# A change to a kernel

A Trainium2 kernel in raw Bass. Each change is traced through the code before it is run; then its result is given, and at the end why.

## The inputs

From the reference program:

~~~python
D_MODEL = 1024
BATCH = 1
SEQ = 128
DEPTH = 2
DEC_BATCH = 1
DEC_SEQ = 256
PAST_LEN = 128
GRID_W = 64
N_MIXERS = 2
N_RWKV_LAYERS = (DEPTH + 1) // 2
N_NA_LAYERS = DEPTH // 2
HEAD_DIM = 64
N_HEADS = D_MODEL // HEAD_DIM
DECAY_LORA = 64
ICLR_LORA = 64
GATE_LORA = 128
WIN_ROWS = 8
WIN_COLS = 16
N_GROUPS = 4
EXPERTS_PER_GROUP = 4
N_EXPERTS = N_GROUPS * EXPERTS_PER_GROUP
TOP_K_IN_GROUP = 2
D_EXPERT = 256
N_MOD = 6
NORM_EPS = 1e-6
GN_EPS = 64e-5
ATTN_BLOCK = 128
kernel_name = 'bidir_rwkv7_natten_hmoe_step'
~~~

The reference program's inputs, by name, type and shape:

~~~text
x_prompt: float32 [1, 128, 1024]
x_sample: float32 [1, 256, 1024]
c: float32 [1, 1024]
state_rwkv: float32 [1, 1, 2, 16, 64, 64]
cache_na_k: float32 [1, 1, 128, 16, 64]
cache_na_v: float32 [1, 1, 128, 16, 64]
c_ctx: float32 [1024]
norm_mix: float32 [2, 1024]
norm_ffn: float32 [2, 1024]
ada_w: float32 [2, 1024, 6144]
ada_b: float32 [2, 6144]
rwkv_mu: float32 [1, 6, 1024]
rwkv_w_r: float32 [1, 1024, 1024]
rwkv_w_k: float32 [1, 1024, 1024]
rwkv_w_v: float32 [1, 1024, 1024]
rwkv_w_o: float32 [1, 1024, 1024]
rwkv_w0: float32 [1, 2, 1024]
rwkv_w1: float32 [1, 2, 1024, 64]
rwkv_w2: float32 [1, 2, 64, 1024]
rwkv_a0: float32 [1, 2, 1024]
rwkv_a1: float32 [1, 2, 1024, 64]
rwkv_a2: float32 [1, 2, 64, 1024]
rwkv_g1: float32 [1, 1024, 128]
rwkv_g2: float32 [1, 128, 1024]
rwkv_k_k: float32 [1, 1024]
rwkv_k_a: float32 [1, 1024]
rwkv_r_k: float32 [1, 16, 64]
rwkv_lnx_g: float32 [1, 1024]
rwkv_lnx_b: float32 [1, 1024]
na_w_qkv: float32 [1, 1024, 3072]
na_w_o: float32 [1, 1024, 1024]
na_rpb: float32 [1, 16, 15, 31]
moe_w_grp: float32 [2, 1024, 4]
moe_b_grp: float32 [2, 4]
moe_w_exp: float32 [2, 1024, 16]
moe_b_exp: float32 [2, 16]
moe_w1: float32 [2, 16, 1024, 256]
moe_w3: float32 [2, 16, 1024, 256]
moe_w2: float32 [2, 16, 256, 1024]
final_norm: float32 [1024]
~~~

## The kernel

This version passes the check below. Parts that the changes do not touch are left out, as marked.

~~~python
from contextlib import ExitStack
import numpy as np
import concourse.bass as bass
from concourse import mybir
F32 = mybir.dt.float32
BF16 = mybir.dt.bfloat16
I32 = mybir.dt.int32
ALU = mybir.AluOpType
ACT = mybir.ActivationFunctionType
AX = mybir.AxisListType
P = 128
D = 1024
DC = D // P
# ... lines 14 to 16 left out
H, HD = 16, 64
NS = 6
PIECE = 2048
NE, DE = 16, 256
# ... lines 21 to 33 left out
GRID, ROWS = 64, LAT // 64
WIN_C = 16
BIG = 1e30
V_NMIX, V_NFFN, V_FIN, V_C, V_CCTX, V_MU, V_KK, V_KA, V_RK = 0, 16, 32, 40, 48, 56, 104, 112, 120
# ... lines 38 to 40 left out
S_Y, S_PF, S_PB, S_AF, S_AB, S_R, S_K, S_V, S_NKK = range(9)
NSLAB = 9
def constants():
    s = np.arange(P)
    same = (s[:, None] // HD) == (s[None, :] // HD)
    out = {
        "c_ident": np.eye(P),
        "c_block": same * 1.0,
# ... lines 49 to 57 left out
    reset = np.ones((P, NT, P + 1))
# ... lines 59 to 74 left out
    out["c_lower"] = np.tile(np.tril(np.ones((16, 16)), -1).reshape(1, 256), (P, 1))
# ... lines 76 to 88 left out
    out["c_count"] = np.concatenate([np.tile(s, (P, 1)), s[:, None] + P * np.arange(2 * NT) + 1,
                                     np.tile(BT * np.arange(1.0, THRESHOLDS + 1), (P, 1)),
                                     np.tile([float(b) for pair in PAIR for b in pair] + [-1.0], (P, 1))], 1)
    return {k: np.ascontiguousarray(v, dtype=np.float32) for k, v in out.items()}
class Kernel:
    def __init__(self, nc, a, ctx):
# ... lines 95 to 102 left out
        self.ws = sb("ws", [P, 2 * 4864])
        self.ident = sb("ident", [P, P])
        self.mean = sb("mean", [P, 1])
        self.vec = sb("vec", [P, NV])
# ... lines 107 to 128 left out
        self.side = [self.slab[:, i, D:D + PIECE] for i in (S_PB, S_AF, S_K, S_V, S_NKK, S_PF)]
# ... lines 130 to 137 left out
    def sem(self, name):
        self.phase_sems.append(self.nc.alloc_semaphore(name=name))
        return self.phase_sems[-1]
# ... lines 141 to 148 left out
    def act3(self, s):
        return self.slab[:, s, 0:DC * T].rearrange("p (c t) -> p c t", c=DC)
# ... lines 151 to 156 left out
def add_pieces(k):
# ... lines 158 to 182 left out
    def experts(layer):
        return [block_piece(n, layer, b) for s, pair in enumerate(PAIR) if s != SIDE
                for n in ("moe_w1", "moe_w3", "moe_w2") for b in pair if b < NE]
# ... lines 186 to 196 left out
    slot, before = n % NS, n - NS
# ... lines 198 to 200 left out
        sem, value = k.used[before]
# ... lines 202 to 219 left out
def phase_inputs(k):
    nc, a = k.nc, k.a
    consts_in, vec_in, x_in = k.sem("consts_in"), k.sem("vec_in"), k.sem("x_in")
# ... lines 223 to 226 left out
    x3 = k.act3(S_Y)
# ... lines 228 to 232 left out
    def _(block):
# ... lines 234 to 243 left out
        def _(act):
            load_tokens(k, act, xt, x_in)
# ... lines 246 to 251 left out
            c2 = k.vec[:, V_C:V_C + 16].rearrange("p (s c) -> p c s", s=2)
# ... lines 253 to 263 left out
        def _(pe):
# ... lines 265 to 272 left out
            pe.wait_ge(x_in, 32)
# ... lines 274 to 280 left out
        def _(dve):
            dve.wait_ge(vec_t, 1)
            nc.vector.tensor_copy(k.vec[:], vp).then_inc(vec_ok, 1)
            dve.wait_ge(vec_ok, 1)
            nc.vector.tensor_scalar(k.omka[:], k.vec[:, V_KA:V_KA + 8], -1.0, 1.0, ALU.mult, ALU.add).then_inc(x_half, 1)
            mu = k.vec[:, V_MU:V_MU + 6 * DC]
# ... lines 287 to 297 left out
class Norm:
    ACT_PART, POOL_PART, DVE_PART = (0, 2, 4, 6), (1, 3, 5), (7,)
    SQ = 5000
    def __init__(self, k, name, x_slab, h_slab, tmp_slab, v_gain, mod_at, banks):
# ... lines 302 to 305 left out
        self.x, self.h, self.tmp = k.act3(x_slab), k.act3(h_slab), k.act3(tmp_slab)
        self.gain = k.vec[:, v_gain:v_gain + DC]
# ... lines 308 to 337 left out
    def take_root(self, act, sums):
        act.wait_ge(self.summed, sums)
        self.k.nc.scalar.activation(self.root, self.ms, ACT.Sqrt, bias=self.k.eps[:]).then_inc(self.rooted, 1)
# ... lines 341 to 349 left out
    def scale(self, dve):
# ... lines 351 to 357 left out
    def shift_act(self, act, part):
        act.wait_ge(self.gained, 1)
        for c in part:
            act.wait_ge(self.scaled, c + 1)
            for s, (t0, t1) in enumerate(((0, CTX), (CTX, T))):
                self.k.nc.scalar.activation(self.h[:, c, t0:t1], self.tmp[:, c, t0:t1], ACT.Identity,
                                            bias=self.k.mod[:, self.mod_at + c, s:s + 1], scale=self.gs[:, c, s:s + 1]).then_inc(self.moved, 1)
    def shift_on(self, eng, ops, part):
        eng.wait_ge(self.gained, 1)
        for c in part:
# ... lines 368 to 376 left out
def phase_ada(k):
# ... lines 378 to 384 left out
    squares = k.act3(S_AF)
    @k.block()
    def _(block):
# ... lines 388 to 425 left out
        def _(dve):
# ... lines 427 to 432 left out
            norm.scale(dve)
            dve.wait_ge(turned, 1)
            bias = k.vec[:, V_ADAB:V_ADAB + 16].rearrange("p (g t) -> p g t", g=4)
            nc.vector.tensor_tensor(k.mod[:, 0:16, :].rearrange("p (g t) s -> p g t s", g=4), acc,
                                    bias.unsqueeze(3).to_broadcast([P, 4, 4, 2]), ALU.add).then_inc(added, 1)
# ... lines 438 to 440 left out
def phase_rwkv_project(k):
# ... lines 442 to 447 left out
    h, both = k.act3(S_PF), k.act3(S_PB)
    MU = [0, 1, 4, 5, 2, 3]
    mix = [k.act3(i) for i in (S_AF, S_AB, S_Y, S_AF, S_AB, S_AF)]
    FREE = [0, 0, 0, 8, 9, 11]
    r3, k3, v3 = k.act3(S_R), k.act3(S_K), k.tok3(S_V)
# ... lines 453 to 464 left out
    def _(block):
        @block.vector
        def _(dve):
            add_sides(0, 4)
            dve.wait_ge(step, 6)
            for i, mu in enumerate(MU):
                for c in range(DC):
# ... lines 472 to 475 left out
                    nc.vector.scalar_tensor_tensor(mix[i][:, c, :], both[:, c, :], k.vec[:, V_MU + 8 * mu + c:V_MU + 8 * mu + c + 1],
# ... lines 477 to 578 left out
            nc.scalar.activation(k.sgate[:], bank(DC + 2)[:, 0:T], ACT.Sigmoid).then_inc(read_out, 1)
            prepare(5)
            o = DC + 3
            for c in range(DC):
                act.wait_ge(proj, o + 1)
                nc.scalar.copy(k3[:, c, :], bank(o)[:, 0:T]).then_inc(read_out, 1)
                o += 1
            for j in range(4):
                for n in range(NT):
                    act.wait_ge(proj, o + 1)
                    nc.scalar.copy(v3[:, n, 256 * j:256 * j + 256], bank(o)[:, 0:256]).then_inc(read_out, 1)
                    o += 1
            act.wait_ge(zero_out, 80)
            act.wait_ge(tables_in, 80)
RATES_T, RESET, NORMS, MIDS = 1024, 5888, 6280, 6432
STATE = (2048, 6912)
ADA = [(0, j) for j in range(4, 12)] + [(1, j) for j in range(12)]
ADA_SLOTS = (5, 0, 1, 2)
def load_ada(k, eng, i):
    n, half = divmod(i, 2)
    layer, j = ADA[n]
    src = k.a["ada_w"][layer].rearrange("(c p) n -> p c n", p=P)[:, 4 * half:4 * half + 4, 512 * j:512 * j + 512]
    eng.dma_start(k.ring[:, ADA_SLOTS[i % 4], :].rearrange("p (c n) -> p c n", c=4), src).then_inc(k.ada_in[i % 4], 16)
def phase_scan(k):
    nc = k.nc
    WORDS = 4864
    k.taken += 1 + NS
    def pair(name):
        return [k.sem(f"scan_{name}{d}") for d in range(2)]
    exp_ar, exp_kb, exp_rest, staged, rate_ok, first_ok, tmp_ok, rest_ok = (pair(n) for n in ("exp_ar", "exp_kb", "exp_rest", "staged", "rate_ok", "first_ok", "tmp_ok", "rest_ok"))
    a_done, a_ok, t_done, t_ok, x_done, x_ok, xt_done, xt_ok = (
        pair(n) for n in ("a_done", "a_ok", "t_done", "t_ok", "x_done", "x_ok", "xt_done", "xt_ok"))
    r_done, r_ok, u_done, u_ok, y_done, y_ok = (pair(n) for n in ("r_done", "r_ok", "u_done", "u_ok", "y_done", "y_ok"))
    half_done, half_ok, late_done, u_all = (pair(n) for n in ("half_done", "half_ok", "late_done", "u_all"))
    khat_ok, kt_done, kt_ok, s_done, s_copied, s_out, s_step, s_ok = (
        pair(n) for n in ("khat_ok", "kt_done", "kt_ok", "s_done", "s_copied", "s_out", "s_step", "s_ok"))
    band_ok, band_out, x_in = (pair(n) for n in ("band_ok", "band_out", "x_in"))
    small_in, solved, z_ok, z_out = (k.sem("scan_" + n) for n in ("small_in", "solved", "z_ok", "z_out"))
    LV = len(LEVELS)
    TILE = [(0, 0), (1, 2), (2, 1)]
    SPREAD = [(c, e) for c in range(2) for e in range(2)]
    def at(step, q, per, local):
        return q * per + (4 * per * step + local)
    ROUNDS = [(step, q) for step in range(3) for q in range(4)]
    LAST = ROUNDS[-1]
    def place(r, d):
        return ROUNDS[r][1], TILE[ROUNDS[r][0]][d], r % 2
    ada_mul, ada_ok, sel_done, sel_ok, mod_ok = (k.sem("scan_" + n) for n in ("ada_mul", "ada_ok", "sel_done", "sel_ok", "mod_ok"))
    MOD_PAIRS = len(ADA) // 2
    z_done, z_read, scanned, mid_ok, centred = (pair(n) for n in ("z_done", "z_read", "scanned", "mid_ok", "centred"))
    kk_scaled, kk_ready, kk_squared, kk_summed, kk_floored, kk_rooted, kk_inverse, cast_done, nkk_ok, state_turned, state_ok, edges_ok, edge_zero = (
# ... lines 630 to 636 stand in the diff
    rate_in = [k.ws[:, RATES_T + T * i:RATES_T + T * i + T] for i in range(2)]
    lora = k.slab[:, S_Y, 0:2 * D]
    reset = k.ws[:, RESET:RESET + NT * (P + 1)]
    norm2, norm, inverse = (k.ws[:, NORMS + 48 * i:NORMS + 48 * i + 48] for i in range(3))
    mid = [k.ws[:, MIDS + 24 * d:MIDS + 24 * d + 24] for d in range(2)]
    state = [k.ws[0:HD, at:at + D] for at in STATE]
    k3, kk, sq = k.act3(S_K), k.act3(S_NKK), k.act3(S_AF)
    sums = k.psum[:, 1, T:T + 48]
    def z_bank(d, i):
        return k.psum[:, 4 * d + 3 * (i % 2), 0:T]
    def norms_of(v, b):
        return v[:, 6 * BATCH[b][0]:6 * BATCH[b][1]]
    class Dir:
        def __init__(self, d):
            w = k.ws[:, WORDS * d:WORDS * (d + 1)]
            lent = k.ring[:, 3 + d, :]
            self.ars, self.kbs = [], []
            for x in (w, lent):
                self.ars.append(x[:, 0:512].rearrange("p (c g t) -> p c g t", c=2, g=2))
                self.kbs.append(x[:, 512:1024].rearrange("p (g c t) -> p g c t", g=2, c=2))
            self.tmp = lent[:, 1024:1280].rearrange("p (c t) -> p c t", c=2)
            self.rate = lent[:, 1280:1536].rearrange("p (c t) -> p c t", c=2)
            self.s = self.s_ctx = lent[:, 1536:1664].rearrange("p (c n) -> p c n", c=2)
            self.s0 = lent[:, 1664:1792].rearrange("p (c n) -> p c n", c=2)
            self.square = lent[0:64, 1792:2048].rearrange("p (i j) -> p i j", i=16)
            self.ak = w[:, 1024:2048].rearrange("p (e c g t) -> p e c g t", e=2, c=2, g=2)
            self.ab = w[:, 2048:3072].rearrange("p (e c g t) -> p e c g t", e=2, c=2, g=2)
            self.x = w[:, 3072:3584].rearrange("p (u t) -> p u t", u=4)
            self.kt = w[:, 3072:3584].rearrange("p (g c f) -> p g c f", g=2, c=2)
            self.xt = w[:, 3584:4096].rearrange("p (u t) -> p u t", u=4)
            self.t1 = w[:, 4096:4352].rearrange("p (u n) -> p u n", u=4)
            self.r = self.t1
            self.u = w[:, 4352:4608].rearrange("p (u n) -> p u n", u=4)
            self.band = lent[:, 1280:1536].rearrange("p (u n) -> p u n", u=4)
            self.v = w[:, 4608:4864].rearrange("p (c e n) -> p c e n", c=2, e=2)
            self.rows = w[:, 4096:4608]
            self.p = k.p4((S_PF, S_PB)[d])
            self.a = k.act3((S_AF, S_AB)[d])
            self.bank = 4 * d
            self.w_end = (k.epe, k.ep0)[d][:, d]
            self.w_mid = (k.ep0, k.epe)[d][:, d]
            self.late = slice(64, 128) if d == 0 else slice(0, 64)
            self.early = slice(0, 64) if d == 0 else slice(64, 128)
            spots = k.a["bands"][d].rearrange("(u n) -> u n", u=4)
            self.band_rows = [spots[:, 4160 * h:4160 * h + 4096].rearrange("u (s n) -> s u n", n=64) for h in range(2)]
            inverses = [k.a["inverses"][(i + d) % 2, d] for i in range(2)]
            self.z_rows = [z.rearrange("(u n) -> u n", u=4)[:, 0:P * P].rearrange("u (s t) -> s u t", t=P) for z in inverses]
        def halves(self, x, level):
            return x.rearrange("p u (b h m) -> p u b h m", h=2, m=1 << level)
    D2 = [Dir(0), Dir(1)]
    small, solution, solution_t = D2[0].square, D2[1].square, k.solution_t[:].rearrange("p (i j) -> p i j", i=16)
# ... lines 688 to 693 left out
    def _(block):
        @block.tensor
        def _(pe):
# ... lines 697 to 704 left out
            def pairs(b, odd, g, done):
                for c in range(2):
                    for e in range(2):
                        rows = slice(64 * e, 64 * e + 64)
# ... lines 709 to 712 left out
            def bands(r, part):
                odd = r % 2
                if part:
                    pe.wait_ge(band_half, r + 1)
                for d, b in enumerate(D2):
                    if part == 0:
                        pe.wait_ge(first_ok[d], 2 * r + 2)
                    for c in range(2):
                        for e in range(2):
                            h = (e + part) % 2
                            rows, toks = slice(64 * e, 64 * e + 64), slice(64 * h, 64 * h + 64)
# ... lines 724 to 726 left out
                last.then_inc((band_half, band_done)[part], 1)
            def modulate(m):
                for n in (2 * m, 2 * m + 1):
                    to_rows = slice(2, 34) if n % 2 == 0 else slice(0, 32)
# ... lines 731 to 744 left out
            def rates_in(lo, hi):
                for i in range(lo, hi):
# ... lines 747 to 750 left out
                    for d in range(2):
                        rows = slice(HD * d, HD * d + HD)
# ... lines 753 to 778 left out
            for part in range(2):
                bands(0, part)
# ... lines 781 to 798 left out
            for step, q in ROUNDS:
# ... lines 800 to 809 left out
                if r == 0:
                    for d in range(2):
                        pe.wait_ge(band_ok[d], 1)
                    for part in range(2):
                        bands(1, part)
                for d, b in enumerate(D2):
# ... lines 816 to 819 left out
                    if d == 1:
                        for n in range(2):
                            pe.wait_ge(band_ok[n], min(r + 2, len(ROUNDS)))
                    pairs(b, odd, 0, a_done[d])
                for i, l in enumerate(LEVELS):
                    for d, b in enumerate(D2):
                        if i == 0:
                            pe.wait_ge(x_in[d], 32 * r + 32)
# ... lines 828 to 830 left out
                        for u in range(4):
                            last = nc.tensor.matmul(k.psum[:, b.bank, 64 * u:64 * u + 64], b.ab[:, u // 2, u % 2, 0, :],
# ... lines 833 to 854 left out
                if step:
                    for d, b in enumerate(D2):
                        for c, e in SPREAD:
                            rows = slice(64 * e, 64 * e + 64)
# ... lines 859 to 871 left out
                def y_values(d):
# ... lines 873 to 875 left out
                    for c, e in SPREAD:
                        rows = slice(64 * e, 64 * e + 64)
                        nc.tensor.matmul(k.psum[rows, b.bank + 3 * e, P * c:P * c + P], b.v[:, c, e, :], b.ak[:, e, c, 1, :],
                                         start=c == 0, stop=False)
                def y_state(d):
                    b = D2[d]
                    for c, e in SPREAD:
                        rows = slice(64 * e, 64 * e + 64)
# ... lines 884 to 888 left out
                for u in range(4):
                    for d, b in enumerate(D2):
                        last = nc.tensor.matmul(k.psum[b.late, b.bank + 1, 64 * u:64 * u + 64], b.ab[b.early, u // 2, u % 2, 0, b.late],
# ... lines 892 to 918 left out
                if r + 2 < len(ROUNDS):
                    bands(r + 2, 0)
                for d, b in enumerate(D2):
                    for c, e in SPREAD:
                        rows = slice(64 * e, 64 * e + 64)
                        out = k.psum[rows, b.bank + 3 * e, P * c:P * c + P]
                        last = nc.tensor.matmul(out, b.u[:, 2 * e + c, :], b.ab[:, e, c, 1, :], start=False, stop=c == 1)
                    last.then_inc(y_done[d], 1)
                if r + 2 < len(ROUNDS):
# ... lines 928 to 931 left out
        def _(act):
            def exps(d, q, n, odd, which):
# ... lines 934 to 937 left out
                for i in which:
                    dst, sign = ((ar[:, :, 0, :], -1), (ar[:, :, 1, :], -1), (kb[:, 0, :, :], 1))[i]
                    nc.scalar.activation(dst, ins[i], ACT.Exp, scale=DECAY * (sign if d == 0 else -sign)).then_inc((exp_ar, exp_rest, exp_kb)[i][d], 1)
# ... lines 941 to 952 left out
            def sigmoids(lo, hi):
                for i in range(lo, hi):
                    kind, c = Z[i]
                    for d, b in enumerate(D2):
                        act.wait_ge(z_done[d], i + 1)
                        if kind == 0:
                            nc.scalar.activation(b.p[:, c, :, 1:P + 1], z_bank(d, i).rearrange("p (n t) -> p n t", n=NT), ACT.Sigmoid,
                                                 bias=k.vec[:, V_W0 + 8 * d + c:V_W0 + 8 * d + c + 1]).then_inc(z_read[d], 1)
                        else:
                            nc.scalar.activation(b.a[:, c, :], z_bank(d, i), ACT.Sigmoid,
                                                 bias=k.vec[:, V_A0 + 8 * d + c:V_A0 + 8 * d + c + 1]).then_inc(z_read[d], 1)
# ... lines 964 to 978 left out
            for d, b in enumerate(D2):
                act.wait_ge(centred[d], 3)
                nc.scalar.activation(k.ep0[:, d, :, :], b.p[:, :, :, 0], ACT.Exp, scale=DECAY).then_inc(edges_ok, 1)
                nc.scalar.activation(k.epe[:, d, :, :], b.p[:, :, :, P], ACT.Exp, scale=-DECAY).then_inc(edges_ok, 1)
# ... lines 983 to 987 left out
            for step, q in ROUNDS:
                odd = q % 2
                r = 4 * step + q
                if (step, q) != LAST:
                    for d in range(2):
                        if r:
                            act.wait_ge(y_done[d], r)
# ... lines 995 to 1008 left out
                for d, b in enumerate(D2):
                    act.wait_ge(r_done[d], r + 1)
                    nc.scalar.copy(b.r.rearrange("p (e c) n -> p e (c n)", e=2), k.psum[:, b.bank:b.bank + 2, 0:P]).then_inc(r_ok[d], 1)
                    if r + 2 < len(ROUNDS):
                        exps(d, *place(r + 2, d), (0,))
                for d, b in enumerate(D2):
                    act.wait_ge(u_done[d], r + 1)
                    nc.scalar.copy(b.u.rearrange("p u n -> p (u n)"), k.psum[:, b.bank + 2, 0:256]).then_inc(u_ok[d], 1)
                    if r + 2 < len(ROUNDS):
# ... lines 1018 to 1024 left out
                if r + 2 < len(ROUNDS):
                    band_copy(r + 2)
        @block.vector
        def _(dve):
            def scaled_ar(d, r):
                q, n, odd = place(r, d)
                ar = D2[d].ars[odd]
                nkk = k.act3(S_NKK)[:, bass.ds(2 * q, 2), bass.ds(P * n, P)]
                dve.wait_ge(exp_ar[d], r + 1)
                nc.vector.tensor_tensor(ar[:, :, 0, :], ar[:, :, 0, :], nkk, ALU.mult).then_inc(first_ok[d], 1)
            def scaled_kb(d, r):
# ... lines 1036 to 1038 left out
                if r == 1:
                    dve.wait_ge(rate_late[d], 1)
# ... lines 1041 to 1043 left out
            def scaled_rest(d, q, n, odd, r):
# ... lines 1045 to 1047 left out
                res, key = (k.act3(i)[:, bass.ds(2 * q, 2), toks] for i in (S_R, S_K))
                dve.wait_ge(exp_rest[d], r + 1)
                nc.vector.tensor_tensor(ar[:, :, 1, :], ar[:, :, 1, :], res, ALU.mult).then_inc(rest_ok[d], 1)
                for c in range(2):
                    nc.vector.tensor_scalar(b.tmp[:, c, :], b.a[:, bass.ds(2 * q + c, 1), toks].squeeze(1),
                                            k.vec[:, bass.ds(2 * q + (V_KA + c), 1)], k.omka[:, bass.ds(2 * q + c, 1)],
# ... lines 1054 to 1059 left out
            def masked(r, d, i):
# ... lines 1061 to 1063 left out
                dst = (b.ab, b.ak)[i].rearrange("p e c g t -> p (e c) g t")
                for part, cols in ((slice(0, P), b.late), (b.early, b.early)):
                    mask = k.causal[part, d, :, cols].unsqueeze(1).to_broadcast([part.stop - part.start, 4, 2, 64])
                    nc.vector.tensor_tensor(dst[part, :, :, cols], src[part, :, :, cols], mask, ALU.mult).then_inc(a_ok[d], 1)
            def scans(lo, hi):
                for c in range(lo, hi):
                    for d in range(2):
                        p = k.slab[:, (S_PF, S_PB)[d], :].rearrange("p (c t) -> p c t", c=DC)
                        dve.wait_ge(z_read[d], Z.index((0, c)) + 1)
                        nc.vector.tensor_tensor_scan(p[:, c, :], reset, p[:, c, :], 0.0, ALU.mult, ALU.add).then_inc(scanned[d], 1)
            def centre(b, ways=(0, 1)):
                lo, hi = (NT * c for c in CENTRES[b])
                for d in ways:
                    p = k.slab[:, (S_PF, S_PB)[d], :].rearrange("p (n t) -> p n t", t=P + 1)[:, lo:hi, :]
                    dve.wait_ge(scanned[d], CENTRES[b][1])
                    nc.vector.tensor_copy(mid[d][:, lo:hi], p[:, :, P // 2]).then_inc(mid_ok[d], 1)
                for d in ways:
                    p = k.slab[:, (S_PF, S_PB)[d], :].rearrange("p (n t) -> p n t", t=P + 1)[:, lo:hi, :]
# ... lines 1082 to 1096 left out
            for c in range(*BATCH[0]):
                nc.vector.tensor_scalar(kk[:, c, :], k3[:, c, :], k.vec[:, V_KK + c:V_KK + c + 1], None, ALU.mult).then_inc(kk_scaled, 1)
# ... lines 1099 to 1125 left out
            for d, b in enumerate(D2):
                nc.vector.memset(b.ak[b.late, :, :, :, b.early], 0.0).then_inc(y_ok[d], 1)
                nc.vector.memset(b.ab[b.late, :, :, :, b.early], 0.0).then_inc(y_ok[d], 1)
# ... lines 1129 to 1133 left out
            for d, b in enumerate(D2):
# ... lines 1135 to 1138 left out
                nc.vector.tensor_tensor(b.rate, k.act3(S_NKK)[:, bass.ds(2 * q, 2), toks], b.a[:, bass.ds(2 * q, 2), toks],
                                        ALU.mult).then_inc(rate_late[d], 1)
                scaled_ar(d, 1)
                scaled_kb(d, 1)
            for step, q in ROUNDS:
# ... lines 1144 to 1165 left out
                ahead = r + 2 < len(ROUNDS)
# ... lines 1167 to 1192 left out
                for d, b in enumerate(D2):
                    n = TILE[step][d]
                    dve.wait_ge(y_done[d], r + 1)
                    if step == 0 and d == 1:
                        dve.wait_ge(y_ok[0], 2 * r + 4)
                    for e in range(2):
                        rows = slice(64 * e, 64 * e + 64)
                        y = k.act3(S_Y)[rows, bass.ds(2 * q, 2), P * n:P * n + P]
# ... lines 1201 to 1207 left out
            bias = k.vec[:, V_ADAB + 16:V_ADAB + 96].unsqueeze(2).to_broadcast([P, 80, 2])
            nc.vector.tensor_tensor(late, late, bias, ALU.add).then_inc(mod_ok, 1)
        @block.gpsimd
        def _(pool):
            def rates(d, r):
                b, (q, n, _) = D2[d], place(r, d)
                toks = bass.ds(P * n, P)
                nc.gpsimd.tensor_tensor(b.rate, k.act3(S_NKK)[:, bass.ds(2 * q, 2), toks], b.a[:, bass.ds(2 * q, 2), toks],
# ... lines 1216 to 1229 left out
                pool.wait_ge(solved, SOLVE * r + 28)
                if r:
                    pool.wait_ge(z_out, 32 * r)
                lower = k.lower[:].rearrange("p (i j) -> p i j", i=16)
                nc.gpsimd.tensor_tensor(solution, small, lower, ALU.mult).then_inc(solved, 1)
                nc.gpsimd.tensor_tensor(solution_t, small.rearrange("p i j -> p j i"), lower.rearrange("p i j -> p j i"),
                                        ALU.mult).then_inc(solved, 1)
                pool.wait_ge(solved, SOLVE * r + 30)
                for x in (solution, solution_t):
                    nc.gpsimd.memset(x.rearrange("p i j -> p (i j)")[:, 0:256:17], 1.0).then_inc(z_ok, 1)
            def squares(lo, hi):
                for c in range(lo, hi):
                    if c < BATCH[0][1]:
                        pool.wait_ge(kk_scaled, c + 1)
                    else:
                        nc.gpsimd.tensor_scalar(kk[:, c, :], k3[:, c, :], k.vec[:, V_KK + c:V_KK + c + 1], None, ALU.mult).then_inc(kk_ready, 1)
                        pool.wait_ge(kk_ready, c - 1)
                    nc.gpsimd.tensor_tensor(sq[:, c, :], kk[:, c, :], kk[:, c, :], ALU.mult).then_inc(kk_squared, 1)
            squares(0, 5)
            pool.wait_ge(nkk_ok, 2)
            for d in range(2):
                pool.wait_ge(z_read[d], 4)
                rates(d, 0)
            squares(5, DC)
            solve(0)
            pool.wait_ge(nkk_ok, DC)
            for d in range(2):
                pool.wait_ge(z_read[d], len(Z))
            pool.wait_ge(state_ok, 2)
            for step, q in ROUNDS:
                odd = q % 2
                r = 4 * step + q
                for d, b in enumerate(D2):
                    n = TILE[step][d]
                    pool.wait_ge(y_ok[d], 2 * r + 2)
                    nc.gpsimd.tensor_copy(b.v.rearrange("p c e n -> p (c e n)"),
                                          k.tok3(S_V)[:, n, bass.ds(256 * q, 256)]).then_inc(staged[d], 1)
                    if step == 2:
                        pool.wait_ge(s_ok[d], 4)
                    nc.gpsimd.tensor_copy(b.s0, k.s0t[:, d, bass.ds(2 * q, 2), :]).then_inc(staged[d], 1)
                if step < 2:
                    for d, b in enumerate(D2):
                        n = TILE[step][d]
                        pool.wait_ge(a_done[d], 2 * r + 2)
                        w_end = b.w_end[:, bass.ds(2 * q, 2), n:n + 1].to_broadcast([P, 2, P])
                        for g in range(2):
                            nc.gpsimd.tensor_tensor(b.kbs[odd][:, g, :, :], b.kbs[odd][:, g, :, :], w_end, ALU.mult).then_inc(khat_ok[d], 1)
                if r + 2 < len(ROUNDS):
                    for d in range(2):
                        pool.wait_ge(first_ok[d], 2 * r + 4)
                        pool.wait_ge(band_out[d], 32 * r + 64)
# ... lines 1281 to 1286 stand in the diff
            def fetch_small(r):
                for d, b in enumerate(D2):
                    sp.wait_ge(band_ok[d], r + 1)
                    for h in range(2):
                        sp.dma_start(b.band_rows[h], b.band[64 * h:64 * h + 64]).then_inc(band_out[d], 16)
                for d in range(2):
                    sp.wait_ge(band_out[d], 32 * r + 32)
                sp.dma_start(small, band_blocks).then_inc(small_in, 16)
            def store_inverse(r):
                sp.wait_ge(z_ok, 2 * r + 2)
                if r:
                    for d in range(2):
                        sp.wait_ge(x_in[d], 32 * r)
                for i, z in enumerate((solution, solution_t)):
                    sp.dma_start(z_blocks[i], z).then_inc(z_out, 16)
            def load_inverse(r):
                sp.wait_ge(z_out, 32 * r + 32)
                for d, b in enumerate(D2):
                    if r:
                        sp.wait_ge(late_done[d], r)
                    sp.dma_start(b.xt, b.z_rows[1]).then_inc(x_in[d], 16)
                for d, b in enumerate(D2):
                    if r and r <= 8:
                        sp.wait_ge(s_done[d], r)
                    sp.dma_start(b.x, b.z_rows[0]).then_inc(x_in[d], 16)
            for i in range(4):
                load_ada(k, sp, i)
            fetch_small(0)
            store_inverse(0)
            load_inverse(0)
            for step, q in ROUNDS:
                r = 4 * step + q
                if (step, q) != LAST:
                    fetch_small(r + 1)
                    for i in range(4 * r + 4, min(4 * r + 8, 2 * len(ADA))):
                        sp.wait_ge(ada_mul, i - 3)
                        load_ada(k, sp, i)
                    store_inverse(r + 1)
                    load_inverse(r + 1)
                if step == 0:
                    for d, b in enumerate(D2):
                        sp.wait_ge(s_copied[d], q + 1)
# ... lines 1329 to 1334 stand in the diff
            for d in range(2):
                sp.wait_ge(s_out[d], 128)
def residual(k, dve, x, c, acc, gate_at, sem):
    for s, (t0, t1) in enumerate(((0, CTX), (CTX, T))):
        k.nc.vector.scalar_tensor_tensor(x[:, c, t0:t1], acc[:, t0:t1], k.mod[:, gate_at + c, s:s + 1], x[:, c, t0:t1],
                                         ALU.mult, ALU.add).then_inc(sem, 1)
def phase_rwkv_out(k):
# ... lines 1342 to 1351 stand in the diff
    cast = k.ws[0:H, 1160:1160 + D].rearrange("h (c p) -> h c p", c=DC)
    var, root, rstd = (k.ws[0:H, 2200 + T * i:2200 + T * i + T] for i in range(3))
    omka2 = k.ws[:, 130:138]
    y, sq, tb = k.act3(S_Y), k.act3(S_PF), k.act3(S_PB)
    norm, router_in = Norm(k, "ffn0", S_AB, S_Y, S_PF, V_NFFN, 24, (3, 4)), k.sem("ffn0_router_in")
    af, ab, r3, k3, v3, xt, x = (k.act3(S_AF), k.act3(S_AB), k.act3(S_R), k.act3(S_K), k.tok3(S_V), k.tok3(S_NKK), k.act3(S_AB))
    @k.block()
# ... lines 1359 to 1365 stand in the diff
                nc.tensor.matmul(k.psum[:, c % 2, 0:T], ones, y[:, c, :], start=True, stop=True).then_inc(mean_done, 1)
            for c in range(DC):
                pe.wait_ge(bonus_t, c + 1)
                if c >= 2:
                    pe.wait_ge(bonus_read, c - 1)
                nc.tensor.matmul(k.psum[:, 3 + c % 2, 0:T], ones, tb[:, c, :], start=True, stop=True).then_inc(bonus_done, 1)
            for c in range(DC):
                if c >= 2:
                    pe.wait_ge(bonus_ok, c - 1)
                for n in range(NT):
                    last = nc.tensor.transpose(k.psum[:, 5 + c % 2, P * n:P * n + P], v3[:, n, P * c:P * c + P], k.ident[:])
                last.then_inc(vt_done, 1)
            for c in range(DC):
                pe.wait_ge(y_squared, c + 1)
                last = nc.tensor.matmul(k.psum[0:H, 2, 0:T], k.headsum[:, H - 2 - 2 * c:2 * H - 2 - 2 * c], sq[:, c, :], start=c == 0, stop=c == DC - 1)
            last.then_inc(var_done, 1)
            pe.wait_ge(x_in, 32)
            for c in range(DC):
                if c >= 2:
                    pe.wait_ge(x_read, c - 1)
                else:
                    pe.wait_ge(bonus_read, 8)
                for n in range(NT):
                    last = nc.tensor.transpose(k.psum[:, 3 + c % 2, P * n:P * n + P], xt[:, n, P * c:P * c + P], k.ident[:])
                last.then_inc(x_turned, 1)
            pe.wait_ge(rstd_ok, 1)
            pe.wait_ge(cast_in, 16)
            g2 = take_piece(k, pe, first)
            for c in range(DC):
                if c >= 2:
                    pe.wait_ge(y_scaled, c - 1)
                else:
                    pe.wait_ge(less_mean, 8)
                nc.tensor.matmul(k.psum[:, c % 2, 0:T], cast[:, c, :], rstd, start=True, stop=True).then_inc(rs_done, 1)
                if c >= 2:
                    pe.wait_ge(y_gated, c - 1)
                nc.tensor.matmul(k.psum[:, (7, 2)[c % 2], 0:T], g2[:, P * c:P * c + P], k.sgate[:], start=True, stop=True).then_inc(g_done, 1)
            k.used[first] = (g_done, 8)
            for o in range(DC):
                if o % 2 == 0:
                    w = piece_cols(take_piece(k, pe, first + 1 + o // 2))
                if o < 2:
                    pe.wait_ge(bonus_ok, 8)
                else:
                    pe.wait_ge(o_read, 2 * (o - 1))
                for c in range(DC):
                    pe.wait_ge(y_gated, c + 1)
                    last = nc.tensor.matmul(k.psum[:, 5 + o % 2, 0:T], w[:, c, P * (o % 2):P * (o % 2) + P], y[:, c, :],
                                            start=c == 0, stop=c == DC - 1)
                last.then_inc(o_done, 1)
                k.used[first + 1 + o // 2] = (o_done, o + 1)
            pe.wait_ge(x_read, 8)
            norm.mean_of_total(pe)
# ... lines 1419 to 1425 stand in the diff
            load_piece(k, sp, first + 17, first + 17)
            load_piece(k, sp, first + 18, first)
            sp.wait_ge(y_gated, 8)
            load_router(k, 0, sp, router_in)
            load_side(k, sp, 0, range(5))
            for n in range(first + 13, first + 17):
                load_piece(k, sp, n, first)
# ... lines 1433 to 1448 stand in the diff
            for c in range(DC):
                act.wait_ge(x_turned, c + 1)
                nc.scalar.copy(x[:, c, :], k.psum[:, 3 + c % 2, 0:T]).then_inc(x_read, 1)
            for c in range(DC):
                act.wait_ge(y_scaled, c + 1)
                nc.scalar.activation(y[:, c, :], y[:, c, :], ACT.Identity, bias=k.vec[:, V_LB + c:V_LB + c + 1],
                                     scale=k.vec[:, V_LG + c:V_LG + c + 1]).then_inc(y_affine, 1)
            norm.warm_root()
            for o in range(DC):
                act.wait_ge(o_read, 2 * o + 2)
                norm.square(act, o)
            norm.take_root(act, 1)
            norm.shift_act(act, Norm.ACT_PART)
        @block.vector
        def _(dve):
            nc.vector.tensor_scalar(omka2, k.omka[:], 2.0, None, ALU.mult).then_inc(omka2_ok, 1)
            dve.wait_ge(omka2_ok, 1)
# ... lines 1466 to 1474 stand in the diff
                nc.vector.scalar_tensor_tensor(tb[:, c, :], r3[:, c, :], k.vec[:, V_RK + c:V_RK + c + 1], tb[:, c, :],
                                               ALU.mult, ALU.mult).then_inc(bonus_t, 1)
            for c in range(DC):
                dve.wait_ge(vt_done, c + 1)
                dve.wait_ge(bonus_read, c + 1)
                nc.vector.tensor_tensor(af[:, c, :], af[:, c, :], k.psum[:, 5 + c % 2, 0:T], ALU.mult).then_inc(bonus_ok, 1)
            dve.wait_ge(var_done, 1)
            nc.vector.tensor_scalar(var, k.psum[0:H, 2, 0:T], 1.0 / HD, GN_EPS, ALU.mult, ALU.add).then_inc(var_eps, 1)
            dve.wait_ge(var_root, 1)
            nc.vector.reciprocal(rstd, root).then_inc(rstd_ok, 1)
            for c in range(DC + 1):
                if c < DC:
                    dve.wait_ge(rs_done, c + 1)
                    nc.vector.tensor_tensor(y[:, c, :], y[:, c, :], k.psum[:, c % 2, 0:T], ALU.mult).then_inc(y_scaled, 1)
                if c:
                    b = c - 1
                    dve.wait_ge(y_affine, b + 1)
                    nc.vector.tensor_tensor(y[:, b, :], y[:, b, :], af[:, b, :], ALU.add).then_inc(y_bonus, 1)
                    dve.wait_ge(g_done, b + 1)
                    dve.wait_ge(y_bonus, b + 1)
                    nc.vector.tensor_tensor(y[:, b, :], y[:, b, :], k.psum[:, (7, 2)[b % 2], 0:T], ALU.mult).then_inc(y_gated, 1)
            dve.wait_ge(x_read, 8)
            norm.gains()
            for o in range(DC):
                dve.wait_ge(o_done, o + 1)
                residual(k, dve, x, o, k.psum[:, 5 + o % 2, 0:T], 16, o_read)
                if o >= 2:
                    norm.add(dve, o - 1)
            norm.add(dve, DC - 1)
            norm.invert(dve)
            norm.scale(dve)
            norm.shift_on(dve, nc.vector, Norm.DVE_PART)
def load_router(k, layer, eng, sem):
    a = k.a
    w, bias = k.ws[:, ROUTER_W:ROUTER_W + DC * 32].rearrange("p (c n) -> p c n", c=DC), k.ws[:, 160:180]
    eng.dma_start(k.ws[:, ROUTER_W + DC * 32:ROUTER_W + DC * 32 + 20], a["c_fold"]).then_inc(sem, 16)
    for n, lo, hi in (("grp", 0, 4), ("exp", 4, 20)):
        eng.dma_start(w[:, :, lo:hi], a["moe_w_" + n][layer].rearrange("(c p) n -> p c n", p=P)).then_inc(sem, 16)
        eng.dma_start(bias[:, lo:hi], a["moe_b_" + n][layer].partition_broadcast(P)).then_inc(sem, 16)
    eng.dma_start(k.ws[:, 180:192], a["c_order"]).then_inc(sem, 16)
    eng.dma_start(k.ws[:, 1024:1024 + P + 2 * NT + THRESHOLDS + 2 * PAIRS], a["c_count"]).then_inc(sem, 16)
def phase_router(k, layer, h_slab):
    nc, a = k.nc, k.a
    names = ("padded", "part_done", "part_ok", "logit_done", "logit_ok", "step", "group", "exps", "rows_turned", "rows_read", "rows_out",
             "chosen", "ranked", "rank_ok", "placed", "listed", "top_ok")
    (padded, part_done, part_ok, logit_done, logit_ok, step, group, exps, rows_turned, rows_read, rows_out,
     chosen, ranked, rank_ok, placed, listed, top_ok) = (k.sem(f"router{layer}_{n}") for n in names)
    h, rows = k.act3(h_slab), k.tok3(S_R)
    w = k.ws[:, ROUTER_W:ROUTER_W + DC * 32].rearrange("p (c n) -> p c n", c=DC)
    fold = k.ws[:, ROUTER_W + DC * 32:ROUTER_W + DC * 32 + 20]
    partial = k.ws[:, ROUTER_W + 300:ROUTER_W + 300 + T]
    bias, order = k.ws[:, 160:180], k.ws[:, 180:192].rearrange("p (n j) -> p n j", n=NT)
# ... lines 1527 to 1553 left out
    both, ones = k.ones16[:, P:P + NT * NE], k.ones16[:, 0:P]
# ... lines 1555 to 1561 left out
    def _(block):
# ... lines 1563 to 1570 left out
        def _(pe):
# ... lines 1572 to 1592 left out
            for n in range(NT):
                for m in range(n + 1):
                    nc.tensor.matmul(k.psum[:, 7, NE * n:NE * n + NE], k.causal[:, 0, 0, :] if m == n else ones,
                                     both[:, NE * m:NE * m + NE], start=m == 0, stop=m == n)
            for m in range(NT):
                last = nc.tensor.matmul(k.psum[:, 7, 3 * NE:4 * NE], ones, both[:, NE * m:NE * m + NE], start=m == 0, stop=m == NT - 1)
# ... lines 1599 to 1616 left out
        def _(pool):
            nc.gpsimd.memset(w[:, :, 20:32], 0.0).then_inc(padded, 1)
            nc.gpsimd.memset(ones, 1.0).then_inc(chosen, 1)
# ... lines 1620 to 1622 left out
        def _(dve):
# ... lines 1624 to 1635 left out
            nc.vector.tensor_tensor(lg, k.psum[:, 1, 0:NT * 20].rearrange("p (n j) -> p n j", n=NT),
                                    bias.unsqueeze(1).to_broadcast([P, NT, 20]), ALU.add).then_inc(logit_ok, 1)
# ... lines 1638 to 1698 left out
ROUTER_W = 6400
WHERE_AT, POS_AT, LAST_AT = 7200, 7220, 7620
WEIGHT_AT = 1192
def phase_moe(k, layer, x_slab, name, v_gain, mod_at):
    nc, a = k.nc, k.a
    first = k.taken
    ringed = [(s, kind, g) for s, pair in enumerate(PAIR) if s != SIDE for kind in range(3) for g, b in enumerate(pair) if b < NE]
    k.taken += len(ringed)
    names = ("gathered0", "gathered1", "y_out0", "y_out1", "turned", "turn_read", "h_done", "silu_ok", "hid_ok", "flipped", "flip_ok",
             "y_done", "y_half0", "y_half1")
    gathered0, gathered1, y_out0, y_out1, turned, turn_read, h_done, silu_ok, hid_ok, flipped, flip_ok, y_done, y_half0, y_half1 = (
# ... lines 1710 to 1716 left out
    x = k.act3(x_slab)
# ... lines 1718 to 1754 left out
    def _(block):
        @block.tensor
        def _(pe):
# ... lines 1758 to 1790 left out
            def outer(s):
# ... lines 1792 to 1796 left out
                for half in range(2):
# ... lines 1798 to 1802 left out
                    last.then_inc(y_done, 1)
                for g in groups(s):
                    spent(s, 2, g, (y_done, 2 * s + 2))
# ... lines 1806 to 1885 left out
        def _(act):
# ... lines 1887 to 1895 left out
            for s in range(PAIRS):
# ... lines 1897 to 1903 left out
                act.wait_ge(y_done, 2 * s + 1)
# ... lines 1905 to 1917 left out
        def _(dve):
# ... lines 1919 to 1929 left out
            for s in range(PAIRS):
# ... lines 1931 to 1941 left out
                if s >= 2:
                    dve.wait_ge(y_done, 2 * s - 2)
                nc.vector.tensor_copy(turned_hid[s % 2].rearrange("q (f s) -> q f s", f=2)[:, :, 0:n],
                                      k.psum[:, 4, 256 * (s % 2):256 * (s % 2) + 256].rearrange("q (f s) -> q f s", f=2)[:, :, 0:n]).then_inc(flip_ok, 1)
                dve.wait_ge(y_done, 2 * s + 2)
# ... lines 1947 to 1962 left out
            if mod_at is not None:
                norm.scale(dve)
# ... lines 1965 to 1967 left out
def phase_qkv(k):
# ... lines 1969 to 1976 left out
    h, q3, k3, v3 = k.act3(S_Y), k.act3(S_PF), k.act3(S_PB), k.tok3(S_V)
# ... lines 1978 to 1982 left out
    bias = slabs[:, 0:H * 6 * GRID].rearrange("p (h e n) -> p h e n", h=H, e=6)
# ... lines 1984 to 1988 left out
    def _(block):
# ... lines 1990 to 2026 left out
        def _(act):
# ... lines 2028 to 2033 left out
            for half in range(2):
                for e in range(6):
                    row = e + 5 - half
                    src = bass.AP(tensor=a["scratch"].tensor, offset=row * P, ap=[[1, GRID], [15 * P, H], [1, GRID]])
                    act.dma_start(bias[64 * half:64 * half + 64, :, e, :], src).then_inc(bias_in, 16)
# ... lines 2039 to 2050 left out
        def _(dve):
# ... lines 2052 to 2056 left out
            for g in range(4):
                part = bias[:, 4 * g:4 * g + 4].rearrange("p h e n -> p (h e) n")
                nc.vector.tensor_tensor(part, part, cap.unsqueeze(1).to_broadcast([P, 24, GRID]), ALU.min).then_inc(capped, 1)
            dve.wait_ge(kc_done, 1)
            nc.vector.tensor_copy(kc.rearrange("p c t -> p (c t)").rearrange("p (b n) -> p b n", b=2), k.psum[:, 6:8, :]).then_inc(kc_ok, 1)
def phase_attention(k):
# ... lines 2063 to 2065 left out
    q3, k3, v3, ot = k.act3(S_PF), k.act3(S_PB), k.tok3(S_V), k.act3(S_Y)
    slabs = k.slab[:, S_R:S_K + 1, :].rearrange("p s n -> p (s n)")
    bias = slabs[:, 0:H * 6 * GRID].rearrange("p (h n) -> p h n", h=H)
# ... lines 2069 to 2072 left out
    CTX_TOP, SELF_TOP = (0, 2, 4, 5), (1, 3)
# ... lines 2074 to 2093 left out
    def _(block):
        @block.tensor
        def _(pe):
            def scores(c, t):
                if c:
                    pe.wait_ge(e_ok, EXPS * (c - 1) + (6, EXPS)[t])
                toks = slice(CTX + P * t, CTX + P * t + P)
                for lo, keys in ((0, k3[:, c, CTX:T]), (LAT, kc[:, c, :])):
                    for e in range(2):
                        rows = slice(64 * e, 64 * e + 64)
                        last = nc.tensor.matmul(score_bank(e, t)[:, lo:lo + keys.shape[-1]], q3[rows, c, toks], keys[rows, :],
                                                start=True, stop=True)
                if t == 0:
                    for e in range(2):
                        rows = slice(64 * e, 64 * e + 64)
# ... lines 2109 to 2130 left out
            def values(c):
# ... lines 2132 to 2135 left out
                for j, v in enumerate((v3[:, 1, :], v3[:, 2, :], v_ctx)):
                    for e in range(2):
                        rows = slice(64 * e, 64 * e + 64)
                        nc.tensor.matmul(k.psum[rows, 6 + c % 2, 0:LAT], v[:, P * c + 64 * e:P * c + 64 * e + 64], turned(c, e, j),
                                         start=j == 0, stop=j == 2)
                for e in range(2):
                    rows = slice(64 * e, 64 * e + 64)
# ... lines 2143 to 2168 left out
        def _(act):
            def exps(c, u):
# ... lines 2171 to 2175 left out
                nc.scalar.activation(probs(c, e, t)[:, 0:LAT], probs(c, e, t)[:, 0:LAT], ACT.Exp, bias=top, scale=-1.0,
                                     accum_out=stats(c, 16 + u, 1)).then_inc(e_ok, 1)
                nc.scalar.activation(probs(c, e, t)[:, LAT:LK], score_bank(e, t)[:, LAT:LK], ACT.Exp, bias=top,
                                     accum_out=stats(c, 20 + u, 1)).then_inc(e_ok, 1)
                if t == 0:
                    nc.scalar.activation(probs_ctx(c, e), score_bank(e, 0)[:, LK:LK + CTX], ACT.Exp,
                                         bias=stats(c, SELF_TOP[e], 1), accum_out=stats(c, 24 + e, 1)).then_inc(e_ok, 1)
# ... lines 2183 to 2198 left out
        def _(dve):
# ... lines 2200 to 2208 left out
            def lat_maxima(c, u):
# ... lines 2210 to 2213 left out
                nc.vector.tensor_tensor_reduce(probs(c, e, t)[:, 0:LAT], score_bank(e, t)[:, 0:LAT], bias[:, 2 * c + e, lo:lo + LAT],
# ... lines 2215 to 2244 left out
def phase_na_out(k):
# ... lines 2246 to 2249 left out
    ot, x = k.act3(S_Y), k.act3(S_AB)
    norm, router_in = Norm(k, "ffn1", S_AB, S_Y, S_PF, V_NFFN + 8, 72, (0, 1)), k.sem("ffn1_router_in")
    @k.block()
    def _(block):
# ... lines 2254 to 2288 left out
        def _(dve):
# ... lines 2290 to 2297 left out
            norm.scale(dve)
            norm.shift_on(dve, nc.vector, Norm.DVE_PART)
def phase_store(k, y_slab, out_slab):
    nc = k.nc
    turned, read_out, stored = (k.sem("store_" + n) for n in ("turned", "read", "stored"))
    y, out = k.act3(y_slab), k.tok3(out_slab)
# ... lines 2304 to 2373 left out
~~~

## The check

Each version is built for the chip and then run in the instruction-level simulator with its race detector on. The run must end, and the outputs must be finite and agree with the reference within bounds. A version can fail by a data race, a semaphore race, a deadlock, NaN or inf, wrong values, a read of memory that it has not written, or a refusal by the build. The simulator fills memory that was never written with NaN and refuses most reads of bytes that still belong to an earlier tile.

## Change 1, to the kernel above

~~~diff
--- before.py
+++ after.py
@@ -630,7 +630,8 @@
         k.sem("scan_" + n) for n in ("kk_scaled", "kk_ready", "kk_squared", "kk_summed", "kk_floored", "kk_rooted", "kk_inverse", "cast_done",
                                      "nkk_ok", "state_turned", "state_ok", "edges_ok", "edge_zero"))
     band_half, band_done = k.sem("scan_band_half"), k.sem("scan_band_done")
-    rate_late = pair("rate_late")
+    rate_late, rate_sums = pair("rate_late"), k.sem("scan_rate_sums")
+    block_in = k.sem("scan_block_in")
     BATCH = [(0, 2), (2, DC)]
     CENTRES = [(0, 2), (2, 4), (4, DC)]
     Z = [(kind, c) for lo, hi in BATCH for kind in range(2) for c in range(lo, hi)]
@@ -1281,6 +1282,11 @@
                         rates(d, r + 2)
                 if (step, q) != LAST:
                     solve(r + 1)
+            sums_of_rates = k.act3(S_PB)
+            pool.wait_ge(exp_rest[1], len(ROUNDS))
+            for g in range(4):
+                part = slice(2 * g, 2 * g + 2)
+                nc.gpsimd.tensor_tensor(sums_of_rates[:, part, :], D2[0].a[:, part, :], D2[1].a[:, part, :], ALU.add).then_inc(rate_sums, 1)
         @block.sync
         def _(sp):
             new = k.a["new_state"][0, 0]
@@ -1329,6 +1335,10 @@
                         dst = new[d][4 * q:4 * q + 4].rearrange("(c e) i j -> e i c j", e=2)
                         for e in range(2):
                             sp.dma_start(dst[e], b.s_ctx[64 * e:64 * e + 64]).then_inc(s_out[d], 16)
+            for d in range(2):
+                sp.wait_ge(y_done[d], len(ROUNDS) - 1)
+            sp.dma_start(k.ws[:, 0:P], k.a["c_block"]).then_inc(block_in, 16)
+            sp.wait_ge(block_in, 16)
             sp.wait_ge(ada_mul, 2 * len(ADA))
             for n in range(k.taken, k.taken + 4):
                 load_piece(k, sp, n, n)
@@ -1342,10 +1352,10 @@
     nc = k.nc
     first = k.taken
     k.taken += 13
-    names = ("block_in", "cast_in", "x_in2", "rates_sum", "bonus_a", "bonus_b", "bonus_t", "mean_done", "less_mean", "y_squared",
+    names = ("cast_in", "x_in2", "bonus_a", "bonus_b", "bonus_t", "mean_done", "less_mean", "y_squared",
              "var_done", "var_eps", "var_root", "rstd_ok", "bonus_done", "bonus_read", "vt_done", "bonus_ok", "rs_done", "y_scaled",
              "y_affine", "y_bonus", "g_done", "y_gated", "x_turned", "x_read", "o_done", "o_read", "omka2_ok")
-    (block_in, cast_in, x_in, rates_sum, bonus_a, bonus_b, bonus_t, mean_done, less_mean, y_squared, var_done, var_eps, var_root,
+    (cast_in, x_in, bonus_a, bonus_b, bonus_t, mean_done, less_mean, y_squared, var_done, var_eps, var_root,
      rstd_ok, bonus_done, bonus_read, vt_done, bonus_ok, rs_done, y_scaled, y_affine, y_bonus, g_done, y_gated, x_turned, x_read,
      o_done, o_read, omka2_ok) = (k.sem("post_" + n) for n in names)
     ones = k.ws[:, 0:P]
@@ -1359,7 +1369,6 @@
     def _(block):
         @block.tensor
         def _(pe):
-            pe.wait_ge(block_in, 16)
             for c in range(DC):
                 if c >= 2:
                     pe.wait_ge(less_mean, c - 1)
@@ -1419,7 +1428,6 @@
             norm.broadcast(pe)
         @block.sync
         def _(sp):
-            sp.dma_start(ones, k.a["c_block"]).then_inc(block_in, 16)
             sp.dma_start(k.ws[0:H, 1160:1160 + D], k.a["c_headcast"]).then_inc(cast_in, 16)
             load_tokens(k, sp, xt, x_in)
             prefetch(k, sp, first - NS + 4, first)
@@ -1433,16 +1441,20 @@
             sp.wait_ge(router_in, 112)
         @block.gpsimd
         def _(pool):
-            for g in range(4):
-                nc.gpsimd.tensor_tensor(tb[:, 2 * g:2 * g + 2, :], af[:, 2 * g:2 * g + 2, :], ab[:, 2 * g:2 * g + 2, :], ALU.add).then_inc(rates_sum, 1)
             norm.shift_on(pool, nc.gpsimd, Norm.POOL_PART)
         @block.scalar
         def _(act):
+            def key_factor(c):
+                nc.scalar.activation(tb[:, c, :], tb[:, c, :], ACT.Identity, bias=omka2[:, c:c + 1],
+                                     scale=k.vec[:, V_KA + c:V_KA + c + 1]).then_inc(bonus_a, 1)
+            act.wait_ge(omka2_ok, 1)
+            key_factor(0)
             for c in range(DC):
+                if c + 1 < DC:
+                    key_factor(c + 1)
                 act.wait_ge(less_mean, c + 1)
                 nc.scalar.activation(sq[:, c, :], y[:, c, :], ACT.Square).then_inc(y_squared, 1)
                 act.wait_ge(bonus_done, c + 1)
-                act.wait_ge(rates_sum, 4)
                 nc.scalar.copy(af[:, c, :], k.psum[:, 3 + c % 2, 0:T]).then_inc(bonus_read, 1)
             act.wait_ge(var_eps, 1)
             nc.scalar.activation(root, var, ACT.Sqrt).then_inc(var_root, 1)
@@ -1466,9 +1478,6 @@
             for c in range(DC):
                 dve.wait_ge(mean_done, c + 1)
                 nc.vector.scalar_tensor_tensor(y[:, c, :], k.psum[:, c % 2, 0:T], -1.0 / HD, y[:, c, :], ALU.mult, ALU.add).then_inc(less_mean, 1)
-                dve.wait_ge(rates_sum, c // 2 + 1)
-                nc.vector.tensor_scalar(tb[:, c, :], tb[:, c, :], k.vec[:, V_KA + c:V_KA + c + 1], omka2[:, c:c + 1],
-                                        ALU.mult, ALU.add).then_inc(bonus_a, 1)
                 dve.wait_ge(bonus_a, c + 1)
                 nc.vector.tensor_tensor(tb[:, c, :], tb[:, c, :], k3[:, c, :], ALU.mult).then_inc(bonus_b, 1)
                 dve.wait_ge(bonus_b, c + 1)
~~~

### Trace

**Step 1, the diff in order.**
- Scan semaphores: adds `rate_sums` and `block_in`.
- Scan Pool tail: waits `exp_rest[1]` at 12, then writes S_PB (3072 columns, four parts) from S_AF plus S_AB.
- Scan SP tail: waits both `y_done` at 11, loads `c_block` into `ws[:, 0:128]`, waits `block_in` 16.
- `phase_rwkv_out` names: `block_in` and `rates_sum` removed.
- Out PE: the `block_in` wait is removed.
- Out SP: the `c_block` load is removed.
- Out Pool: the four adds into `tb` are removed.
- Out ACT: adds `key_factor(c)`, in place on `tb[:, c, :]`, counting `bonus_a`; removes the `rates_sum` 4 wait.
- Out DVE: removes the `rates_sum` wait and the `tensor_scalar` that counted `bonus_a`.

**Step 2, Pool tail against the readers of S_PB.** In the scan S_PB is `D2[1].p`, read by the ACT `exps`. Does `exp_rest[1] >= 12` cover the `exp_ar` and `exp_kb` reads of round 11 too? The lines placing these calls are partly left out. On PE, `bands(11, 0)` runs inside round 9, waits `first_ok[d]` at 24, and stands before the matmuls that raise `y_done[d]` to 10. A count of 24 needs both the scaled ar and the scaled kb of round 11, hence both exponentials. ACT in round 10 waits `y_done[d]` at 10. The rest exponential of round 11 overwrites a half of `ars[1]` that round 9 still uses, so it belongs behind that wait; its exact line is not printed. On that placement it is the last read of S_PB, and the ScalarE queue is strict FIFO.

**Step 3, Pool operands.** Both inputs and the output are SBUF, legal on GpSimd. S_AF and S_AB are written by `sigmoids`, and Pool has already passed `z_read[d] >= len(Z)`. The printed later users in the scan only read them. The `p` layout takes 8·3·129 = 3096 columns and `act3` takes 3072, so the write stays inside the slab. Pool reaches the wait after its last round, and ACT does not need this tail, so no cycle forms there.

**Step 4, the `c_block` load.** `ws[:, 0:128]` is columns 0 to 127 of `D2[0].ars[0]`, which even rounds use. The last even round is 10. PE raises `y_done[d]` once per round, so 11 means round 10's matmuls are past, and round 11 uses `ars[1]` in the lent ring slot. `bands(10)` is issued in round 8. Other fixed scan regions of `ws` start at 1024 or above. SP has issued `load_inverse(11)` before this wait, so PE can reach `y_done` 11. The wait `block_in` 16 ensures that all data landed: the Trainium skill's DMA page says the full 16 is what means this. `omka2` sits at 130 to 138, outside the loaded columns.

**Step 5, operands of `key_factor`.** ACTIVATE computes func(scale·in + bias), so Identity with scale `V_KA + c` and bias `omka2[:, c]` gives the removed `tensor_scalar`'s value. `omka2` is written by DVE with `omka2_ok` 1, and ACT waits for that. The values agree; the question left is order.

**Step 6, who waits for whom in the out phase.** The printed loops are:
- PE, first loop over all 8 chunks: `if c >= 2: pe.wait_ge(less_mean, c - 1)`, then the mean matmul, `mean_done`.
- PE, second loop, only after the first: `pe.wait_ge(bonus_t, c + 1)`, then the matmul that counts `bonus_done`.
- DVE, per c: wait `mean_done` c+1; `less_mean`; wait `bonus_a` c+1; `bonus_b`; wait it; `bonus_t`.
- ACT: wait `omka2_ok`; `key_factor(0)`; per c: `key_factor(c+1)`; wait `less_mean` c+1; square; wait `bonus_done` c+1; copy to `af`.

The numbering shows that no PE line is missing between the `for` and the mean matmul: after the removed `block_in` wait come the `for`, the `if` and the wait, and then the matmul. The DVE lines up to `dve.wait_ge(bonus_b, c + 1)` and the ACT loop are complete in the diff as well.

**Step 7, run by hand.**
- ACT: `key_factor(0)` and `key_factor(1)` bring `bonus_a` to 2.
- PE: means 0 and 1 bring `mean_done` to 2.
- DVE c=0: `less_mean` = 1, `bonus_a` 1 is met, `bonus_t` = 1.
- ACT c=0: `less_mean` 1 is met, it squares chunk 0, then waits `bonus_done` 1.
- PE c=2 (needs `less_mean` 1): `mean_done` = 3.
- DVE c=1: `less_mean` = 2, `bonus_a` 2 is met, `bonus_t` = 2.
- PE c=3 (needs 2): `mean_done` = 4.
- DVE c=2: `mean_done` 3 is met, `less_mean` = 3. Then it waits `bonus_a` 3.
- PE c=4 (needs 3): `mean_done` = 5.
- PE c=5 needs `less_mean` 4, and the count is 3.

Can `bonus_a` reach 3? It needs `key_factor(2)`, issued in ACT iteration 1, behind the iteration 0 wait `bonus_done` 1. Can `bonus_done` reach 1? Its matmul is in PE's second loop, behind means 5, 6 and 7. Can `less_mean` reach 4? DVE counts it in iteration 3, behind the wait `bonus_a` 3.

The cycle is ACT on PE (`bonus_done` 1), PE on DVE (`less_mean` 4), DVE on ACT (`bonus_a` 3). No other printed line increments any of the three.

**Step 8, was this cycle present before?** Previously `bonus_a` was counted by DVE itself after `rates_sum` from Pool, which waited for nobody. DVE could then run all eight iterations with PE alone and PE reached its second loop. The change creates the DVE-on-ACT edge with a lead of only one chunk, while PE needs `less_mean` 6 to finish its first loop.

**Step 9, the remaining places.** Removing `rates_sum` 4 from ACT leaves the copies to `af` and the later writes to `x` (S_AB) behind the earlier block's adds; the lines of `k.block()` that part the phases are left out. The SP and Pool changes in the out phase add no wait.

**Step 10, weighing.** The scan-side moves look covered, apart from unseen lines. The stall in `phase_rwkv_out` does not depend on timing, since each engine's stream is in order and the counts are fixed. The forecast is a deadlock with ACT at `bonus_done` 1, DVE at `bonus_a` 3 and PE at `less_mean` 4.

Verdict before the run: it deadlocks (chance of passing: 2 in 100).

### Result

The version deadlocked.

~~~text
DeadlockException: Deadlock detected!
simulate(): machine quiescent with 49 timeline(s) still parked — deadlock:
  core 0 I-6663: parked on SemWait { wait: SyncWait { sync_type: semaphore, id: 119, ant_name: Some("post_less_mean"), wait_mode: sem_ge_imm, wait_value: Some(4), wait_reg: None }, receive_overhead_ns: 29 }
  core 0 I-6959: parked on SemWait { wait: SyncWait { sync_type: semaphore, id: 133, ant_name: Some("post_g_done"), wait_mode: sem_ge_imm, wait_value: Some(8), wait_reg: None }, receive_overhead_ns: 0 }
  core 0 I-6985: parked on SemWait { wait: SyncWait { sync_type: semaphore, id: 147, ant_name: Some("ffn0_gained"), wait_mode: sem_ge_imm, wait_value: Some(1), wait_reg: None }, receive_overhead_ns: 8 }
  core 0 I-7002: parked on SemWait { wait: SyncWait { sync_type: semaphore, id: 125, ant_name: Some("post_bonus_done"), wait_mode: sem_ge_imm, wait_value: Some(1), wait_reg: None }, receive_overhead_ns: 8 }
[cut]
~~~

## Trying a fix

Step 7 found this cycle. The cut message shows `post_less_mean` at 4, PE's wait for chunk 5, and `post_bonus_done` at 1, ACT's first; DVE's `bonus_a` wait for 3 is not shown. `key_factor(2)` must precede ACT's first `bonus_done` wait; issuing all eight first removes that dependence.

~~~diff
--- before.py
+++ after.py
@@ -1449,8 +1449,7 @@
                                      scale=k.vec[:, V_KA + c:V_KA + c + 1]).then_inc(bonus_a, 1)
             act.wait_ge(omka2_ok, 1)
-            key_factor(0)
             for c in range(DC):
-                if c + 1 < DC:
-                    key_factor(c + 1)
+                key_factor(c)
+            for c in range(DC):
                 act.wait_ge(less_mean, c + 1)
                 nc.scalar.activation(sq[:, c, :], y[:, c, :], ACT.Square).then_inc(y_squared, 1)
~~~

After `omka2_ok`, ACT raises `bonus_a` to 8 without waiting for PE, so DVE and PE can finish the mean loop and PE reaches `bonus_done`. Each factor still touches its own chunk once, and DVE waits for `c + 1`. The count and values stay the same. The deadlock could have hidden a race of the moved sums with out-phase accesses behind it, whose cover rests on left-out lines and the likely phase barrier. That risk looks modest. Chance of passing: 87 in 100.

The patched version passed the check.

The run confirms that the build and the simulator accept all eight `key_factor` calls before the squares; the patched version was not run on a chip. This cures the fault and adds no wait. It gives up the interleaving: ACT's first square now queues behind eight factors, where five would break the cycle. Another place to mend is PE, which could start its bonus matmuls among the mean matmuls.

## Why change 1 failed

An engine's waits stand in stream order, and no other printed line counts these semaphores, so the counts alone decide. Before the change DVE counted `bonus_a` itself and, beyond PE's means and its own earlier results, needed only Pool's adds, which waited for nobody. The Trainium skill's page on debugging hangs names an unsatisfiable set of semaphore waits as a cause of hangs, so a chip should hang too (not run).

The trace in hindsight. The forecast of a deadlock was right, by the right cause; step 7 decided it and holds on recounting. Step 2 rested partly on the unprinted placement of the round 11 rest exponential, and step 9 on the left-out body of `k.block()`. Step 4 was wrong that the other scan regions of `ws` start at 1024 or above: `D2[0].kbs[0]` starts at column 512, which is still clear of the 128 loaded columns. The patched version keeps the early Pool adds, the moved `c_block` load and the dropped `rates_sum` wait, so the check found no fault in them; that settles nothing about the chip.

To carry over. When work moves from one in-order engine to another that also waits on later results, run all the engines' loops by hand until the lead is used up: here a lead of one `key_factor` met a consumer phase that starts only after eight producer trips.
